# Hand-over from the output projection to the feed-forward: scratch for the squared and differenced activations, weight prefetch, and order of the split and weight-sum work

A Trainium2 kernel in raw Bass, reviewed for correctness before it was run.

## The reference

~~~python
import math
import jax, jax.numpy as jnp
from jax import lax
import numpy as np
D_MODEL = 1024
BATCH = 1
SEQ = 512
DEPTH = 1
DEC_BATCH = 8
DEC_SEQ = 8
PAST_LEN = 4096
PAGE_SIZE = 128
N_META = 16
D_LRU = 1024
LRU_BLOCKS = 16
LRU_BW = D_LRU // LRU_BLOCKS
LRU_CONV = 4
LRU_C = 8.0
ML_HEADS = 4
D_ML = 1024
ML_DH = D_ML // ML_HEADS
MLSTM_CHUNK = 64
D_FF = 2816
FFN_CONV = 3
N_IN = D_LRU + 4 * D_ML + 2 * ML_HEADS + 2 * D_MODEL
EPS = 1e-6
kernel_name = "hawk_mlstm_parallel_gated_convffn_step"
def rms_norm(x, g):
    xf = x.astype(jnp.float32)
    out = xf * lax.rsqrt(jnp.mean(xf * xf, axis=-1, keepdims=True) + EPS)
    return (out * g.astype(jnp.float32)).astype(x.dtype)
def causal_dwconv(u, buf, w, b):
    L = u.shape[1]
    W = w.shape[0]
    full = jnp.concatenate([buf.astype(u.dtype), u], axis=1)
    out = b + sum(full[:, j:j + L] * w[j] for j in range(W))
    return out, full[:, L:]
def rg_lru(x, h0, w_r, b_r, w_i, b_i, lam):
    B, L, C = x.shape
    xb = x.reshape(B, L, LRU_BLOCKS, LRU_BW)
    r = jax.nn.sigmoid(jnp.einsum('blnc,ncd->blnd', xb, w_r).reshape(B, L, C) + b_r)
    i = jax.nn.sigmoid(jnp.einsum('blnc,ncd->blnd', xb, w_i).reshape(B, L, C) + b_i)
    log_a = -LRU_C * r.astype(jnp.float32) * jax.nn.softplus(-lam.astype(jnp.float32))
    a = jnp.exp(log_a)
    inp = jnp.sqrt(-jnp.expm1(2.0 * log_a)) * (i * x).astype(jnp.float32)
    def step(h, t):
        a_t, u_t = t
        h = a_t * h + u_t
        return h, h
    h_last, hs = lax.scan(step, h0.astype(jnp.float32),
                          (jnp.swapaxes(a, 0, 1), jnp.swapaxes(inp, 0, 1)))
    return jnp.swapaxes(hs, 0, 1).astype(x.dtype), h_last
def mlstm_chunk(carry, inp):
    C, n, m = carry
    q, k, v, ig, lf = inp
    L = q.shape[2]
    b = jnp.cumsum(lf, axis=-1)
    causal = jnp.tril(jnp.ones((L, L), dtype=bool))
    dmat = jnp.where(causal, b[..., :, None] - b[..., None, :] + ig[..., None, :], -jnp.inf)
    inter = b + m[..., None]
    m_t = jnp.maximum(jnp.max(dmat, axis=-1), inter)
    w = jnp.exp(dmat - m_t[..., None])
    s = jnp.einsum('bhtd,bhsd->bhts', q, k) * w
    e_int = jnp.exp(inter - m_t)
    num = jnp.einsum('bhts,bhsv->bhtv', s, v) + e_int[..., None] * jnp.einsum('bhtd,bhdv->bhtv', q, C)
    den = jnp.sum(s, axis=-1) + e_int * jnp.einsum('bhtd,bhd->bht', q, n)
    h = num / jnp.maximum(jnp.abs(den), jnp.exp(-m_t))[..., None]
    bL = b[..., -1]
    g = bL[..., None] - b + ig
    m_new = jnp.maximum(bL + m, jnp.max(g, axis=-1))
    decay = jnp.exp(bL + m - m_new)
    wk = jnp.exp(g - m_new[..., None])
    C_new = decay[..., None, None] * C + jnp.einsum('bhs,bhsd,bhsv->bhdv', wk, k, v)
    n_new = decay[..., None] * n + jnp.einsum('bhs,bhsd->bhd', wk, k)
    return (C_new, n_new, m_new), h
def mlstm_seq(q, k, v, ig, lf, C, n, m, lead):
    B, H, Ltot, _ = q.shape
    carry = (C, n, m)
    outs = []
    if lead > 0:
        carry, h0 = mlstm_chunk(carry, (q[:, :, :lead], k[:, :, :lead], v[:, :, :lead],
                                        ig[:, :, :lead], lf[:, :, :lead]))
        outs.append(h0)
    T = Ltot - lead
    cs = math.gcd(T, MLSTM_CHUNK)
    nc = T // cs
    def to_chunks(a):
        a = a[:, :, lead:]
        a = a.reshape(a.shape[:2] + (nc, cs) + a.shape[3:])
        return jnp.moveaxis(a, 2, 0)
    carry, hs = lax.scan(mlstm_chunk, carry,
                         (to_chunks(q), to_chunks(k), to_chunks(v), to_chunks(ig), to_chunks(lf)))
    hs = jnp.moveaxis(hs, 0, 2).reshape(B, H, T, v.shape[-1])
    outs.append(hs)
    return jnp.concatenate(outs, axis=2), carry
def conv_ffn(xn, buf, w_up, cw, cb, w_down):
    up = xn @ w_up
    upc, new_buf = causal_dwconv(up, buf, cw, cb)
    val, gate = jnp.split(upc, 2, axis=-1)
    return (jax.nn.gelu(gate) * val) @ w_down, new_buf
def block(x, lead, st, lp):
    lru_conv_buf, lru_h, C, n, m, ffn_buf = st
    sdt = lru_h.dtype
    B, L, _ = x.shape
    xn = rms_norm(x, lp['norm1_g'])
    z = xn @ lp['w_in'] + lp['b_in']
    sizes = [D_LRU, D_ML, D_ML, D_ML, D_ML, ML_HEADS, ML_HEADS, D_MODEL]
    u, q, k, v, o, ipre, fpre, ga, gb = jnp.split(z, np.cumsum(sizes).tolist(), axis=-1)
    uc, new_lru_conv = causal_dwconv(u, lru_conv_buf, lp['lru_conv_w'], lp['lru_conv_b'])
    ha, new_lru_h = rg_lru(uc, lru_h, lp['lru_w_r'], lp['lru_b_r'], lp['lru_w_i'], lp['lru_b_i'], lp['lru_lambda'])
    def heads(a):
        return a.reshape(B, L, ML_HEADS, ML_DH).transpose(0, 2, 1, 3).astype(jnp.float32)
    qh = heads(q) * (ML_DH ** -0.5)
    kh = heads(k)
    vh = heads(v)
    ig = ipre.astype(jnp.float32).transpose(0, 2, 1)
    lf = jax.nn.log_sigmoid(fpre.astype(jnp.float32)).transpose(0, 2, 1)
    hb, (Cn, nn_, mn) = mlstm_seq(qh, kh, vh, ig, lf, C.astype(jnp.float32), n.astype(jnp.float32),
                                  m.astype(jnp.float32), lead)
    hb = hb.transpose(0, 2, 1, 3)
    hb = hb * lax.rsqrt(jnp.mean(hb * hb, axis=-1, keepdims=True) + EPS)
    hb = (hb.reshape(B, L, D_ML) * lp['mlstm_head_g'].astype(jnp.float32)).astype(x.dtype) * jax.nn.sigmoid(o)
    merged = jax.nn.sigmoid(ga) * (ha @ lp['w_branch_a']) + jax.nn.sigmoid(gb) * (hb @ lp['w_branch_b'])
    x = x + merged @ lp['w_out']
    f, new_ffn = conv_ffn(rms_norm(x, lp['norm2_g']), ffn_buf, lp['w_up'], lp['ffn_conv_w'],
                          lp['ffn_conv_b'], lp['w_down'])
    x = x + f
    return x, (new_lru_conv.astype(sdt), new_lru_h.astype(sdt), Cn.astype(sdt), nn_.astype(sdt),
               mn.astype(sdt), new_ffn.astype(sdt))
def setup_inputs(seed: int = 0) -> dict:
    key = jax.random.key(seed)
    ks = jax.random.split(key, 32)
    def nrm(k, shape, s):
        return jax.random.normal(k, shape, jnp.float32) * s
    f_off = D_LRU + 4 * D_ML + ML_HEADS
    b_in = nrm(ks[11], (DEPTH, N_IN), 0.01)
    b_in = b_in.at[:, f_off:f_off + ML_HEADS].add(jnp.linspace(3.0, 6.0, ML_HEADS))
    a0 = jax.random.uniform(ks[18], (DEPTH, D_LRU), jnp.float32, minval=0.9, maxval=0.999)
    s0 = a0 ** (1.0 / LRU_C)
    lru_lambda = jnp.log(s0) - jnp.log1p(-s0)
    return {
        "x_prompt": nrm(ks[0], (BATCH, SEQ, D_MODEL), 1.0),
        "x_sample": nrm(ks[1], (DEC_BATCH, DEC_SEQ, D_MODEL), 1.0),
        "state_lru_conv": nrm(ks[2], (DEPTH, DEC_BATCH, LRU_CONV - 1, D_LRU), 1.0),
        "state_lru_h": nrm(ks[3], (DEPTH, DEC_BATCH, D_LRU), 0.5),
        "state_mlstm_C": nrm(ks[4], (DEPTH, DEC_BATCH, ML_HEADS, ML_DH, ML_DH), 0.05),
        "state_mlstm_n": nrm(ks[5], (DEPTH, DEC_BATCH, ML_HEADS, ML_DH), 0.05),
        "state_mlstm_m": nrm(ks[6], (DEPTH, DEC_BATCH, ML_HEADS), 1.0),
        "state_ffn_conv": nrm(ks[7], (DEPTH, DEC_BATCH, FFN_CONV - 1, 2 * D_FF), 1.0),
        "meta_tokens": nrm(ks[8], (N_META, D_MODEL), 1.0),
        "norm1_g": 1.0 + nrm(ks[9], (DEPTH, D_MODEL), 0.02),
        "w_in": nrm(ks[10], (DEPTH, D_MODEL, N_IN), D_MODEL ** -0.5),
        "b_in": b_in,
        "lru_conv_w": nrm(ks[12], (DEPTH, LRU_CONV, D_LRU), LRU_CONV ** -0.5),
        "lru_conv_b": nrm(ks[13], (DEPTH, D_LRU), 0.01),
        "lru_w_r": nrm(ks[14], (DEPTH, LRU_BLOCKS, LRU_BW, LRU_BW), LRU_BW ** -0.5),
        "lru_b_r": nrm(ks[15], (DEPTH, D_LRU), 0.01),
        "lru_w_i": nrm(ks[16], (DEPTH, LRU_BLOCKS, LRU_BW, LRU_BW), LRU_BW ** -0.5),
        "lru_b_i": nrm(ks[17], (DEPTH, D_LRU), 0.01),
        "lru_lambda": lru_lambda,
        "mlstm_head_g": 1.0 + nrm(ks[19], (DEPTH, D_ML), 0.02),
        "w_branch_a": nrm(ks[20], (DEPTH, D_LRU, D_MODEL), D_LRU ** -0.5),
        "w_branch_b": nrm(ks[21], (DEPTH, D_ML, D_MODEL), D_ML ** -0.5),
        "w_out": nrm(ks[22], (DEPTH, D_MODEL, D_MODEL), D_MODEL ** -0.5),
        "norm2_g": 1.0 + nrm(ks[23], (DEPTH, D_MODEL), 0.02),
        "w_up": nrm(ks[24], (DEPTH, D_MODEL, 2 * D_FF), D_MODEL ** -0.5),
        "ffn_conv_w": nrm(ks[25], (DEPTH, FFN_CONV, 2 * D_FF), FFN_CONV ** -0.5),
        "ffn_conv_b": nrm(ks[26], (DEPTH, 2 * D_FF), 0.01),
        "w_down": nrm(ks[27], (DEPTH, D_FF, D_MODEL), D_FF ** -0.5),
        "final_g": 1.0 + nrm(ks[28], (D_MODEL,), 0.02),
    }
def reference(x_prompt, x_sample, state_lru_conv, state_lru_h, state_mlstm_C, state_mlstm_n,
              state_mlstm_m, state_ffn_conv, meta_tokens, norm1_g, w_in, b_in, lru_conv_w, lru_conv_b,
              lru_w_r, lru_b_r, lru_w_i, lru_b_i, lru_lambda, mlstm_head_g, w_branch_a, w_branch_b,
              w_out, norm2_g, w_up, ffn_conv_w, ffn_conv_b, w_down, final_g):
    dt = x_prompt.dtype
    bp = x_prompt.shape[0]
    meta = jnp.broadcast_to(meta_tokens[None].astype(dt), (bp, N_META, D_MODEL))
    xp = jnp.concatenate([meta, x_prompt], axis=1)
    xs = x_sample
    new_p = []
    new_s = []
    for l in range(DEPTH):
        lp = {
            'norm1_g': norm1_g[l], 'w_in': w_in[l], 'b_in': b_in[l],
            'lru_conv_w': lru_conv_w[l], 'lru_conv_b': lru_conv_b[l],
            'lru_w_r': lru_w_r[l], 'lru_b_r': lru_b_r[l], 'lru_w_i': lru_w_i[l], 'lru_b_i': lru_b_i[l],
            'lru_lambda': lru_lambda[l], 'mlstm_head_g': mlstm_head_g[l],
            'w_branch_a': w_branch_a[l], 'w_branch_b': w_branch_b[l], 'w_out': w_out[l],
            'norm2_g': norm2_g[l], 'w_up': w_up[l], 'ffn_conv_w': ffn_conv_w[l],
            'ffn_conv_b': ffn_conv_b[l], 'w_down': w_down[l],
        }
        zero = (jnp.zeros((bp, LRU_CONV - 1, D_LRU), dt), jnp.zeros((bp, D_LRU), dt),
                jnp.zeros((bp, ML_HEADS, ML_DH, ML_DH), dt), jnp.zeros((bp, ML_HEADS, ML_DH), dt),
                jnp.zeros((bp, ML_HEADS), dt), jnp.zeros((bp, FFN_CONV - 1, 2 * D_FF), dt))
        xp, sp = block(xp, N_META, zero, lp)
        xs, ss = block(xs, 0, (state_lru_conv[l], state_lru_h[l], state_mlstm_C[l], state_mlstm_n[l],
                               state_mlstm_m[l], state_ffn_conv[l]), lp)
        new_p.append(sp)
        new_s.append(ss)
    def stk(lst, i):
        return jnp.stack([t[i] for t in lst], axis=0)
    y_prompt = rms_norm(xp[:, N_META:], final_g)
    y_sample = rms_norm(xs, final_g)
    return (y_prompt, y_sample,
            stk(new_p, 0), stk(new_p, 1), stk(new_p, 2), stk(new_p, 3), stk(new_p, 4), stk(new_p, 5),
            stk(new_s, 0), stk(new_s, 1), stk(new_s, 2), stk(new_s, 3), stk(new_s, 4), stk(new_s, 5))
_drawn_inputs = setup_inputs
def setup_inputs(seed=0):
    import zlib
    import numpy as np
    out = dict(_drawn_inputs(seed))
    spreads = {}
    factors = {'state_mlstm_n': 3.005,
     'lru_b_r': 23.396,
     'lru_b_i': 8.0,
     'mlstm_head_g': 8.0,
     'norm2_g': 2.866,
     'ffn_conv_b': 7.805,
     'final_g': 7.474}
    for name, (base, spread) in spreads.items():
        noise = np.random.default_rng([zlib.crc32(name.encode()), seed]).standard_normal(out[name].shape)
        drawn = base * np.exp(spread * noise) if base else spread * noise
        out[name] = __import__('jax').numpy.asarray(drawn.astype(out[name].dtype))
    for name, factor in factors.items():
        out[name] = (out[name] * factor).astype(out[name].dtype)
    return out
~~~

## The kernel before

This version passed the check below.

Parts that the change does not touch are left out, as marked.

~~~python
import numpy as np
import concourse.bass as bass
from concourse import mybir
from contextlib import ExitStack
F32 = mybir.dt.float32
F32R = mybir.dt.float32r
ALU = mybir.AluOpType
ACT = mybir.ActivationFunctionType
AX = mybir.AxisListType
ds = bass.ds
D = 1024
P = 128
KT = D // P
SEQ, META = 512, 16
TP = SEQ + META
NB, LS = 8, 8
T = TP + NB * LS
M0 = META - 2
HALF = M0 + 2 * P
BEGIN = 512 - HALF
HALF_D = T // 2
TD = T - META
TT = -(-T // P)
LAST = T - (TT - 1) * P
TAIL = LAST - NB * LS
NS = NB + 1
HEADS, DH = 4, 256
LW, FW = 4, 3
FF = 2816
UPT = 2 * FF // P
HK = FF // P // 2
BW = 64
EPS = 1e-6
LRU_C = 8.0
LSE_TERMS = 8
LSE_MID = 3
NEG = -1.0e30
D_MAX = 1.0e22
COL_I = D + 4 * D
COL_F = COL_I + HEADS
COL_GA = COL_F + HEADS
COL_GB = COL_GA + D
C_N1, C_N2, C_BIN, C_BGA, C_BGB, C_CW, C_CB, C_BR, C_BI = 0, 8, 16, 56, 64, 72, 104, 112, 120
C_LAM, C_HG, C_H0 = 128, 136, 144
C_NS, C_FCB, C_FG = 256, 320, 364
C_FCW = (384, 384 + UPT, 512)
C_LC = (640, 768)
C_FC = 896
NROW = 15
COL_GROUPS = ((0, 8), (8, NROW))
ROWS = [128, 80, 116, 88, 44, 96, 96] + [88] * 8
B_GATE, B_U, B_GA, B_HEAD0, B_WA = 0, 1, 9, 17, 25
B_HEAD = B_WA
B_GB = B_HEAD + 8 * HEADS
B_WB = B_GB + 8
B_OUT = B_WB + 8
B_FFN = B_OUT + 8
T_COLS = 0
T_XN = 1
XN = 16
T_COLS2 = T_XN + XN
T_U = T_COLS2 + 2
T_GA = T_U + 8
T_HEAD0 = T_GA + 8
RAW = 2
SPLIT = 2 * P
GATE_W = 32 + HEADS
# ... lines 68 to 70 left out
PARTS = (1, 2, 0, 3)
TILES, T_NEXT = {}, T_HEAD0
for h_ in range(-1, HEADS):
# ... lines 74 to 77 left out
    if h_ < 0:
        T_WA = T_NEXT
        T_NEXT += 8
LRU_TURN = (4, 6, 9, 11, 13, 15, 17, 19)
LRU_EXP = (5, 7, 10, 12, 14, 16, 18, 20)
LRU_ROOT = (6, 8, 12, 14, 16, 18, 21, 21)
LRU_SPLIT = (7, 9, 13, 15, 17, 19, 22, 23)
LRU_SWAP = (0, 6, 7, 9, 12, 14, 16, 18)
U0 = LW - 1
US = U0 + TP
UGR = LW - 1 + LS
UW = US + UGR * NB
UN = UW - (LW - 1)
UH = UN // 2
# ... lines 92 to 97 left out
TW = TT * P
PAIR = 2 * LS
VW = DH + 1
VE = DH + 2
SPILL = (2, 6, 7)
# ... lines 103 to 110 left out
ORDER = (0, 2, 4, 6, 1, 3, 5, 7)
NKW, NZ = TT + 2, TT + NB
C_SLOTS = NB
# ... lines 114 to 116 left out
T_WB = T_NEXT
T_OUT = T_WB + 8
T_FFN = T_OUT + 8
FC_SET = P // 18
FC = -(-UPT // FC_SET)
TB = 4 * T
SLOT = 4 * HK * P
WS = P + 16
LINE = 256
SHIFT = 192
UP0 = FW - 1
US0 = UP0 + SEQ
UG = FW - 1 + LS
UW_F = US0 + UG * NS
CV_N = SEQ + UG * NB
NPAIR = UPT // 2
QK = KT // 2
QN = QK * P
QT = (TD + 2) // 2 + 1
QS = T - QT - M0
UH_F = SEQ + UP0 - QS
GROUP, LAG, GROUPS = 4, 5, 6
RING = 7
# ... lines 140 to 169 left out
PIECES = tuple(weight_order())
UNIT = {key: n for n, key in enumerate(PIECES)}
DOWN = tuple(key for key in PIECES if key[0] == "D")
DOWN_AT = {key: n for n, key in enumerate(DOWN)}
QUARTER = {"B11": 0, "B21": 1, "T1": 2, "B22": 3, "T3": 4}
X_FIRST = {"B11": 1, "T3": 2}
X_LATER = {"T1": 1, "B21": 2, "T2": 3, "B22": 4, "T4": 5}
def x_count(op, k):
    return 2 * k + X_FIRST[op] if op in X_FIRST else 2 * QK + 5 * k + X_LATER[op]
FINAL = 8 * (GROUPS - 2)
PE_ONCE = {name: n + 1 for n, name in enumerate(("rms_turned", "gate_psum", "gate_summed", "lc_done", "gt_done", "n_turned", "ssum_done", "fc_done"))}
ACT_ONCE = {name: n + 1 for n, name in enumerate(("rms_copied", "lam_exp", "gate_copied", "gate_evicted", "gate_exp", "lc_ready", "guard_ready", "n_ready", "frms", "fc_evicted"))}
# ... lines 182 to 185 left out
SPLIT_BY_DVE = ()
SPLIT_AT = {key: n + 1 for n, key in enumerate(key for key in PIECES if key[0] not in SPLIT_BY_DVE)}
# ... lines 188 to 234 left out
ADDED = numbered(key for key in sum_order() if key[0] != "C21")
SCALED = numbered(sum_order())
READY = numbered(key for key in sum_order() if key[0] in ("C21", "C22"))
WEIGHT_SUM = numbered(weight_sum_order())
COPIED = numbered(copy_order())
TAPPED = numbered(tap_order())
# ... lines 241 to 269 left out
def hybrid_layer(nc, a, o):
    w_in, b_in = a["w_in"][0], a["b_in"][0]
    ctx = ExitStack()
    with ctx:
# ... lines 274 to 276 left out
        def sem(name):
            return ctx.enter_context(nc.semaphore(name))
# ... lines 279 to 283 left out
        SB_HEAD = 6 * TB + 10272 + 640
# ... lines 285 to 303 left out
        SB = SB_HEAD
# ... lines 305 to 358 left out
        ph = sb("p_hi", [P, P], o_h + 2 * SB, F32R)
        ql = sb("q_lo", [P, 2, T], o_h + 2 * SB, F32R)
        spill_at = o_c + SPILL[0] * TB
        vh = sb("v_hi", [P, 4, VE], spill_at, F32R)
        ch = sb("c_hi", [P, 2, VE], spill_at + 4128, F32R)
        cl = sb("c_lo", [P, 2, VE], spill_at + 6208, F32R)
        kl = sb("k_lo", [P, DH], spill_at + 8288, F32R)
        qh = [sb(f"q_hi{n}", [P, 2, P], spill_at + 9312 + 1024 * n, F32R) for n in range(2)]
        assert 9312 + 2048 <= (SPILL[2] - SPILL[0]) * TB
        n_rows = sb("n_rows", [72, P], end[0] + 1024)
        mask = sb("mask", [P, 2, P], end[5])
        gbs = sb("sig_gb", [P, 8, T], o_h)
        mh = shifted("mh", o_h + SB + LINE - 96)
        ml = shifted("ml", o_h + SB + LINE - 96 + 8 * TB)
        fst = [sb(f"f_stage{s}", [P, 5, QN], o_h + 20 * QN * s) for s in range(2)]
        xsq = sb("x_sq", [P, T - M0], o_h + 20 * QN)
        xsum = sb("x_sum", [P, QK, QT], o_h + 20 * QN + TB)
        xdiff = sb("x_diff", [P, QT], o_h + 20 * QN + TB + 4 * QK * QT)
        rrow = sb("rms_row", [P, T], o_h + 81632)
        flast = sb("f_last", [P, UPT, 18], o_h + 81632)
        xfour = sb("x_four", [P, QT], o_h + 81632 + TB)
        rbc = sb("rstd", [P, T - M0], o_p + 512 * NROW + 1024 + 1024 + 8 * TW + 1312 - 1024)
        fout = sb("f_out", [18 * FC_SET, FC, P], o_c + 3 * TB)
        gh = [sb(f"gh{s}", [P, GROUP, TD], o_h + SB + LINE - 96 + 8 * GROUP * TD * s, F32R) for s in range(2)]
        gl = [sb(f"gl{s}", [P, GROUP, TD], o_h + SB + LINE - 96 + 8 * GROUP * TD * s + 4 * GROUP * TD, F32R) for s in range(2)]
        f_ring = 8 * QK * WS
        ring_at = [o_h + 63200 + f_ring * s if s < 4 else f_ring * (s - 4) for s in range(RING)]
        fhi = [sb(f"f_hi{s}", [P, QK * WS], ring_at[s], F32R) for s in range(RING)]
        flo = [sb(f"f_lo{s}", [P, QK * WS], ring_at[s] + 4 * QK * WS, F32R) for s in range(RING)]
        r = f_ring * (RING - 4)
        up = sb("up", [P, 2, UW_F], r)
        r += 8 * UW_F
        s_one, s_two, s_five = sb("sum_one", [P, QT], r), sb("sum_two", [P, QT], r + 1184), sb("part_five", [P, QT], r + 2 * 1184)
        r += 3 * 1184
        val_taps = sb("val_taps", [P, CV_N + 4], r)
        r += 4 * CV_N + 32
        later_sum = {op: sb(f"weight_sum_{op}", [P, QN], r + 4 * QN * n) for n, op in enumerate(("T2", "T4"))}
        r += 8 * QN + 1760
        dst = [sb(f"d_stage{s}", [P, QN], r + 4 * QN * s) for s in range(2)]
        r += 8 * QN
        x_ops = ("B11", "T3", "B21", "T1", "T2", "T4", "B22")
        x_at = [r + 4 * QK * QT * n for n in range(12)] + [o_h + 40 * QN, o_p + 512 * NROW + 1024]
        assert x_at[11] + 4 * QK * QT <= o_b
        fxh = {op: sb(f"fx_{op}", [P, QK, QT], x_at[2 * n], F32R) for n, op in enumerate(x_ops)}
        fxl = {op: sb(f"fx_{op}_lo", [P, QK, QT], x_at[2 * n + 1], F32R) for n, op in enumerate(x_ops)}
        o_fin = r
        whi3 = sb("whi_third", [P, HK * P], o_p - 2 * SLOT - 64, F32R)
        wlo3 = sb("wlo_third", [P, HK * P], o_p - SLOT - 64, F32R)
        gate_in_w = stage[:, 0, D + 296:D + 296 + 8 * KT].rearrange("p (k c) -> p k c", c=8)
        gate_z = sb("gate_z", [P, T], o_b + 7 * TB)
        def by_halves(ap):
            return ap.rearrange("p (h t) -> p h t", h=2)
        def gate_rows_of(ap, j):
            return bass.AP(ap.tensor, ap.offset + 32 * j, [ap.ap[0], [HEADS, 2], [1, HEADS]])
        def spaced(w):
            return w[:, 0:KT * WS].rearrange("p (k m) -> p k m", m=WS)[:, :, 0:P]
        def packed(ap):
            return ap.rearrange("p (k m) -> p k m", m=P)
        def piece(key):
            if key[0] == "D":
                return dst[DOWN_AT[key] % 2][:, 0:P * group_size(key[1])]
            if key[0] in ("T2", "T4"):
                return later_sum[key[0]][:, :] if key[1] else fst[0][:, ("T2", "T4").index(key[0])]
            return fst[key[1] % 2][:, QUARTER[key[0]]]
        def blocks_of(key):
            return group_size(key[1]) if key[0] == "D" else QK
        def in_blocks(w, key):
            kn = blocks_of(key)
            return w[:, 0:kn * WS].rearrange("p (k m) -> p k m", m=WS)[:, :, 0:P]
        FIN = META + TW
# ... lines 429 to 459 left out
        adram = nc.dram_tensor("decay_rows", [HEADS, TW], F32, kind="Internal").ap()
        xdram = nc.dram_tensor("x_turned", [P, 8 * T], F32, kind="Internal").ap()
        rdram = nc.dram_tensor("rms_rows", [TW], F32, kind="Internal").ap()
        hdram = nc.dram_tensor("head_rows", [DH, TW], F32, kind="Internal").ap()
        kdram, vdram = (nc.dram_tensor(n_, [TW, DH], F32, kind="Internal").ap() for n_ in ("key_rows", "value_rows"))
        mdram = nc.dram_tensor("merged_rows", [P, SPILL[2] - SPILL[0], T - M0], F32, kind="Internal").ap()
        ydram = nc.dram_tensor("out_rows", [TD, D], F32, kind="Internal").ap()
        edram = nc.dram_tensor("inter_rows", [HEADS, T], F32, kind="Internal").ap()
        ring = ctx.enter_context(nc.psum_tensor("ring", [P, 2, 2, 512], F32))
        bank = ctx.enter_context(nc.psum_tensor("bank", [P, 4, 512], F32))
        wide = [ring[:, s].rearrange("p h t -> p (h t)") for s in range(2)]
        def X(n):
            return bank[:, n % 2, 272:272 + P]
        def Y(n):
            return bank[:, n % 2, 0:VE]
        def NU(n):
            return bank[:, n % 2, 400:432]
        ZP = bank[:, 2:4, 0:VE]
        by = bank[:, 2]
        def bank2(s):
            return bank[:, 2 * s:2 * s + 2].rearrange("p h t -> p (h t)")
        def of(z, t0=0, t1=T):
            return z[:, BEGIN + t0:BEGIN + t1]
        def of_down(z, t0, t1=T):
            return z[:, 512 - HALF_D + t0:512 - HALF_D + t1]
        def of_first(z, t0=0, t1=T):
            return z[:, SPLIT + t0:SPLIT + t1]
        def ring_bank(n):
            return ring[:, n % 4 // 2, n % 2]
        def turned(n):
            if n < 8:
                return ring_bank(n // 2)[:, SPLIT * (n % 2):SPLIT * (n % 2) + SPLIT]
            return ring_bank(n)[:, 0:T - SPLIT]
        def first_z(g):
            return bank2(g)[:, SPLIT - BEGIN:] if g < RAW else wide[(T_U + g) % 2]
        def halves(m0):
            return (m0, HALF), (HALF, T)
        pool_ = bank[:, :, :].rearrange("p h t -> p (h t)")
        cv = (val_taps[:, 0:CV_N], pool_[:, 0:CV_N])
        sample_product = pool_[:, CV_N:CV_N + TD - SEQ]
        acc_a = (bank[:, 2, 0:QT], bank[:, 3, 0:QT])
        acc_b, acc_c = ring[:, 0, 0, 0:QT], ring[:, 0, 1, 0:QT]
        def acc(i, op):
            return {"B21": acc_b, "T1": acc_c, "B22": acc_c}[op] if op in ("B21", "T1", "B22") else acc_a[i % 2]
        def down_out(g, m):
            if g < GROUPS - 2:
                return wide[1]
            return (wide[1], wide[0], bank2(1), wide[1], wide[0], bank2(1), wide[0], wide[1])[m]
        late_ring = wide
        def final(i):
            return bank[:, i, 0:2 * P] if i < 4 else late_ring[1][:, 0:2 * P]
        fsum = late_ring[0][:, 0:2], late_ring[0][:, 512:512 + TT - 2]
        CUT = META + 2 * P
# ... lines 513 to 523 left out
        rinv_done, xs_act, xs_dve, x_rescaled = sem("rinv_done"), sem("xs_act"), sem("xs_dve"), sem("x_rescaled")
        rms_done, x_sq = sem("rms_done"), sem("x_sq")
        gate_sel_ready = sem("gate_sel_ready")
        rates, gate_abs, gates_ready = sem("rates"), sem("gate_abs"), sem("gates_ready")
# ... lines 528 to 550 left out
        hb_hi, hb_lo, m_done, m_hi, m_lo = (
            sem("hb_hi"), sem("hb_lo"), sem("m_done"), sem("m_hi"), sem("m_lo"))
        xsq_done, sq_added, x2_hi, x2_lo, x2_sum = (
            sem("xsq_done"), sem("sq_added"), sem("x2_hi"), sem("x2_lo"), sem("x2_sum"))
        d_loaded, t_done, part_copied = [sem("d_loaded0"), sem("d_loaded1")], sem("t_done"), sem("part_copied")
        sum_added, sum_scaled, val_conv, hist_done = sem("sum_added"), sem("sum_scaled"), sem("val_conv"), sem("hist_done")
# ... lines 557 to 575 left out
        def _(sp):
# ... lines 577 to 764 left out
            for h in range(HEADS):
                for n in range(2 if h else 3, 8):
                    if h and n == 3:
                        store_heads(h - 1)
                    elif h and n == 4:
                        load_heads(h - 1)
                    if h + 1 == HEADS and n in (5, 6):
# ... lines 772 to 836 left out
                                 w_up.rearrange("(k p) m -> p k m", p=P)[:, :, c0:c0 + P]).then_inc(pair_loaded[i % 2], 16)
            def load_down(g, m):
                n = DOWN_AT["D", g, m]
                if n >= 2:
                    sp.wait_ge(piece_split, split_done(*DOWN[n - 2]))
                sp.dma_start(dst[n % 2][:, 0:P * group_size(g)].rearrange("p (k m) -> p k m", m=P),
                             w_down.rearrange("(k p) m -> p k m", p=P)[:, GROUP * g:GROUP * g + group_size(g), P * m:P * m + P]
                             ).then_inc(d_loaded[n % 2], 16)
            for f in range(8):
                if f == 4:
                    sp.wait_ge(m_done, 8)
                    load_pair(0)
                b = B_OUT + f
                sp.wait_ge(w_lo, b - 1)
                load(b, b % 2, a["w_out"][0], slice(P * f, P * f + P))
            sp.wait_ge(sq_added, 8)
            sp.wait_ge(x2_lo, x_count("B22", QK - 1))
            load_pair(1)
            for i in range(1, NPAIR):
                d = down_at(i + 1)
                if d:
                    load_down(*d)
                if i + 1 < NPAIR:
                    load_pair(i + 1)
                if d:
                    load_down(d[0], d[1] + 1)
            sp.wait_ge(n_out, 32)
            for key in DOWN[FINAL:]:
                load_down(key[1], key[2])
            def fc_store(j):
                def blocks(rows_):
                    c = rows_.rearrange("r (ft c) -> r ft c", c=P)
# ... lines 869 to 977 left out
        def _(act):
            st = Chain(act, act_step)
            def hi(b, slot, n, t, loaded):
                act.wait_ge(w_loaded[slot], loaded)
                if t is not None:
                    act.wait_ge(tile_done, t)
                act.activation(spaced(whi[:, slot]), packed(stage[:, slot, 0:n]), ACT.Copy).then_inc(w_hi, 1)
            def loads_of(b):
                return 16 * ((b + 1) // 2)
            def past():
# ... lines 988 to 1011 left out
            def rms_of(i):
                n = P if i < TT - 1 else LAST
                if i in (1, 2):
                    act.wait_ge(x_sq, i)
                act.activation(rms[0:n, i:i + 1], ss[0:n, i:i + 1], ACT.Sqrt, scale=1.0 / D,
                               bias=eps[0:n]).then_inc(rms_done, 1)
# ... lines 1018 to 1062 left out
            xn_high(11)
            act.wait_ge(w_loaded[1], loads_of(3))
            act.activation(spaced(whi3), packed(stage[:, 1, 0:D]), ACT.Copy).then_inc(w_hi, 1)
            x_copy(11)
# ... lines 1067 to 1073 left out
            act.wait_ge(pe_once, PE_ONCE["rms_turned"])
            act.activation(rms_rows[:, :], bank[0:TT, 0, 0:P], ACT.Copy).then_inc(act_once, 1)
            for n in range(2):
                act.wait_ge(tile_evicted, T_COLS2 + n)
# ... lines 1078 to 1184 left out
            act.wait_ge(pe_once, PE_ONCE["gate_psum"])
            act.activation(by_halves(gate_z[:, :]), bank[:, 2:4, 0:T // 2], ACT.Copy).then_inc(act_once, 1)
            for g in range(RAW, 31):
                lru_period(g)
# ... lines 1189 to 1202 left out
                elif g == 24:
                    act.wait_ge(pe_once, PE_ONCE["lc_done"])
                    st(act.activation(conv_out[:, :], bank2(0)[0:27, :], ACT.Copy))
                    act.activation(h_out[:, :], bank2(1)[0:72, 0:P], ACT.Copy).then_inc(act_once, 1)
            act.wait_ge(pe_once, PE_ONCE["gt_done"])
            act.activation(guard, bank[:, 3, 0:4 * TT], ACT.Exp, scale=-1.0).then_inc(act_once, 1)
            spread(0)
            def squares(h, c):
# ... lines 1211 to 1239 left out
            for h in range(HEADS):
                for n in range(8):
                    if n == 0:
                        prob_hi(h, 0)
                    elif n < 4:
                        state_hi(h, n - 1)
                        prob_hi(h, n)
# ... lines 1247 to 1263 left out
            for f in (6, 7):
                act.wait_ge(head_done, 2 * (HEADS - 1) + f - 5)
                hb_split(f)
            hi(B_WB + 1, (B_WB + 1) % 2, D, T_WB, loads_of(B_WB + 1))
            def wb_pair(i):
                for j in range(2):
                    f = 2 * i + j
                    if not isinstance(i, int) or f:
                        hi(B_WB + f + 1, (B_WB + j + 1) % 2, D, T_WB + f, 16 * i + loads_of(B_WB + j + 1))
                    act.wait_ge(m_done, f + 1)
                    past()
# ... lines 1275 to 1279 left out
            with act.Fori(2, 4) as i:
                wb_pair(i)
            def piece_hi(n):
                key = PIECES[n]
                op, i = key[0], key[1]
                if op == "D":
                    d = DOWN_AT[key]
                    act.wait_ge(d_loaded[d % 2], 16 * (d // 2 + 1))
                elif op[0] == "T":
                    act.wait_ge(t_done, WEIGHT_SUM[op, i])
                else:
                    act.wait_ge(pair_loaded[i % 2], pair_in(i))
                if n >= RING:
                    act.wait_ge(tile_done, unit_done(*PIECES[n - RING]))
                act.activation(in_blocks(fhi[n % RING], key), packed(piece(key)), ACT.Copy).then_inc(piece_rounded, 1)
            def ahead(*key):
                if UNIT[key] + RING < len(PIECES):
                    piece_hi(UNIT[key] + RING)
            def gain(f):
                return cols[:, C_N2 + f:C_N2 + f + 1]
            def x_high(op, k, in_, f=None):
                act.activation(fxh[op][:, k], in_, ACT.Copy, scale=1.0 if f is None else gain(f)).then_inc(x2_hi, 1)
            act.wait_ge(m_lo, 8)
            for f in range(8):
                b, t, k_ = B_OUT + f, T_OUT + f, f % QK
                if f < 7:
                    hi(b + 1, (b + 1) % 2, D, t, loads_of(b + 1))
                act.wait_ge(tile_evicted, t + 1)
                one, two = resid[:, f, M0:M0 + QT], resid[:, f, T - QT:]
                if f < QK:
                    x_high("B11", k_, one, f)
                    act.activation(xsum[:, k_], two, ACT.Copy, scale=gain(f))
                    act.wait_ge(x2_sum, f + 1)
                    x_high("T3", k_, xdiff[:, :], f)
                else:
                    n = QK + 3 * k_
                    act.wait_ge(x2_sum, n + 1)
                    x_high("T1", k_, xsum[:, k_])
                    x_high("B21", k_, one, f)
                    act.wait_ge(x2_sum, n + 2)
                    x_high("T2", k_, xdiff[:, :])
                if f:
                    act.wait_ge(sq_added, f)
                act.activation(xsq[:, :], resid[:, f, M0:], ACT.Square).then_inc(xsq_done, 1)
                if f >= QK:
                    act.wait_ge(x2_sum, n + 3)
                    x_high("B22", k_, xfour[:, :])
                    x_high("T4", k_, two, f)
                if f == 4:
                    piece_hi(0)
                elif f == 5:
                    piece_hi(1)
                    piece_hi(2)
                elif f == 6:
                    piece_hi(3)
                    act.activation(misc[:, 205:206], eps, ACT.Sqrt)
                    act.wait_ge(w_lo, B_FFN)
                    piece_hi(4)
                    piece_hi(5)
            act.wait_ge(pe_once, PE_ONCE["ssum_done"])
            act.activation(rbc[:, :], of(wide[1], M0), ACT.Sqrt, scale=1.0 / D, bias=eps).then_inc(act_once, 1)
            piece_hi(6)
            hist = cols[:, C_FC:C_FC + P * NB].rearrange("p (b c) -> p b c", c=P)
            def history(i, j):
                ft = i + UPT // 2 * j
                if i:
                    act.wait_ge(gate_conv if j else val_conv, i)
                act.activation(grouped(up[:, j, US0:UW_F - UG], UG)[:, :, 0:FW - 1], hist[:, :, ft:ft + UPT + 1:UPT], ACT.Copy
                               ).then_inc(hist_done, 1)
            def part_one(i):
                act.wait_ge(tile_done, unit_done("B11", i))
                if i:
                    act.wait_ge(sum_added, ADDED["C11", i - 1])
                act.activation(s_one[:, 0:QS], acc(i, "B11")[:, 0:QS], ACT.Copy).then_inc(part_copied, 1)
            def part_five(i):
                act.wait_ge(tile_done, unit_done("T1", i))
                if i:
                    act.wait_ge(sum_added, ADDED["C22", i - 1])
                act.activation(s_five[:, :], acc(i, "T1"), ACT.Copy).then_inc(part_copied, 1)
            def part_two(i):
                act.wait_ge(tile_done, unit_done("T2", i))
                if i:
                    act.wait_ge(sum_added, ADDED["C12", i - 1])
                act.activation(s_two[:, 0:QS], acc(i, "T2")[:, 0:QS], ACT.Copy).then_inc(part_copied, 1)
            def first_tap(i, j):
                ft = i + UPT // 2 * j
# ... lines 1366 to 1385 left out
            for i in range(NPAIR):
# ... lines 1387 to 1397 left out
                if d:
                    ahead("D", *d)
                ahead("T1", i)
                ahead("B21", i)
                ahead("T2", i)
                if i:
                    product_hi(i - 1)
                if d:
                    ahead("D", d[0], d[1] + 1)
                ahead("B22", i)
                ahead("T3", i)
                if i:
# ... lines 1410 to 1466 left out
        def _(dve):
# ... lines 1468 to 1471 left out
            def square_tile(i, count):
# ... lines 1473 to 1475 left out
                if count:
                    dve.wait_ge(x_sq, count)
                stt(out=x_scaled[i][0:n, :], in0=x_tok[0:n, i], scalar=1.0, in1=x_tok[0:n, i], op0=ALU.mult,
                    op1=ALU.mult, accum_out=ss[0:n, i:i + 1]).then_inc(x_sq, 1)
            def invert(i):
                n = P if i < TT - 1 else LAST
                dve.wait_ge(rms_done, i + 1)
                dve.reciprocal(rinv[0:n, i:i + 1], rms[0:n, i:i + 1]).then_inc(rinv_done, 1)
            def scale_tile(i, c0, c1):
                n = P if i < TT - 1 else LAST
                dve.wait_ge(rinv_done, i + 1)
                if i < TT - 1:
                    dve.wait_ge(x_sq, i)
                ts(x_scaled[i][0:n, c0:c1], x_tok[0:n, i, c0:c1], rinv[0:n, i:i + 1], None, ALU.mult).then_inc(xs_dve, 1)
            def xn_low(n):
# ... lines 1491 to 1546 left out
            def lru_rates():
                L_ = cols[:, C_LAM:C_LAM + 8]
                mul_add(lam[0], L_, -1.0, L_, ALU.mult, ALU.max).then_inc(rates, 1)
            def lru_rates_rest():
                L_ = cols[:, C_LAM:C_LAM + 8]
# ... lines 1552 to 1640 left out
            def gates_inter():
                A, M = yy, s4
# ... lines 1643 to 1740 left out
            for h in range(HEADS):
# ... lines 1742 to 1777 left out
                for c in range(TT):
# ... lines 1779 to 1811 left out
                    def update_sample(idx):
                        dve.wait_ge(z_done, kap + idx + 2)
                        C, col = state(h, idx).rearrange("p i v -> p (i v)"), TP + LS * ORDER[idx] + LS - 1
                        mul_add(C, C, ebc[:, col:col + 1], bank[:, idx % 4]).then_inc(z_evicted, 1)
                    def y_evict():
                        dve.wait_ge(y_done, n + 1)
# ... lines 1818 to 1889 left out
                    for j in range(2):
# ... lines 1891 to 1893 left out
                        dve.wait_ge(c_out[4 + j], 16 * (HEADS - 1))
                        st(mul_add(hb[:, f, M0:N0], bank2(j)[:, M0:N0], gcol, so[s][:, j, M0:N0], ALU.mult, ALU.mult))
                        st.wait()
                        mul_add(grouped(hb[:, f, N0:T], PAIR), late_pairs(bank2(j)[:, N0:TW]), gcol,
                                grouped(so[s][:, j, N0:T], PAIR), ALU.mult, ALU.mult).then_inc(head_done, 1)
            for f in range(2, 8):
# ... lines 1900 to 1928 left out
            with dve.Fori(3, 4) as i:
                wb_pair(i)
            dve.wait_ge(tile_evicted, T_OUT)
            def weight_sums(i):
                dve.wait_ge(pair_loaded[i % 2], pair_in(i))
                w = fst[i % 2]
                tt(w[:, 4], w[:, 3], w[:, 2], ALU.subtract).then_inc(t_done, 1)
                tt(w[:, 2], w[:, 2], w[:, 0], ALU.subtract).then_inc(t_done, 1)
            def weight_sum_two(i):
                w = fst[i % 2]
                dve.wait_ge(t_done, WEIGHT_SUM["T1", i])
                if i == 0:
                    dve.wait_ge(piece_split, split_done("B11", 0))
                elif i == 1:
                    dve.wait_ge(tile_done, T_OUT + 8)
                else:
                    dve.wait_ge(piece_split, split_done("T2", i - 1))
                tt(piece(("T2", i)), w[:, 2], w[:, 3], ALU.subtract).then_inc(t_done, 1)
            def weight_sum_four(i):
                dve.wait_ge(t_done, WEIGHT_SUM["T2", i])
                if i == 0:
                    dve.wait_ge(piece_split, split_done("B21", 0))
                elif i > 1:
                    dve.wait_ge(piece_split, split_done("T4", i - 1))
                tt(piece(("T4", i)), fst[i % 2][:, 1], piece(("T2", i)), ALU.add).then_inc(t_done, 1)
            def gain(f):
                return cols[:, C_N2 + f:C_N2 + f + 1]
            def halves_of(f):
                return resid[:, f, M0:M0 + QT], resid[:, f, T - QT:]
            def x_low(op, k, in_, f=None):
                dve.wait_ge(x2_hi, x_count(op, k))
                if f is None:
                    tt(fxl[op][:, k], in_, fxh[op][:, k].bitcast(F32), ALU.subtract).then_inc(x2_lo, 1)
                else:
                    mul_add(fxl[op][:, k], in_, gain(f), fxh[op][:, k].bitcast(F32), ALU.mult, ALU.subtract).then_inc(x2_lo, 1)
            st(dve.memset(rbc[:, :], 0.0))
            for f in range(8):
                t, k_ = T_OUT + f, f % QK
                one, two = halves_of(f)
                dve.wait_ge(x_rescaled, f + 1)
                dve.wait_ge(tile_done, t + 1)
                tt(resid[:, f, M0:], of(wide[t % 2], M0), resid[:, f, M0:], ALU.add).then_inc(tile_evicted, 1)
                dve.wait_ge(tile_evicted, t + 1)
                if f < QK:
                    tt(xdiff[:, :], one, two, ALU.subtract).then_inc(x2_sum, 1)
                    x_low("B11", k_, one, f)
                    x_low("T3", k_, xdiff[:, :], f)
                else:
                    n = QK + 3 * k_
                    dve.wait_ge(x2_hi, x_count("T3", k_))
                    mul_add(xsum[:, k_], two, gain(f), xsum[:, k_]).then_inc(x2_sum, 1)
                    dve.wait_ge(x2_sum, n + 1)
                    mul_add(xdiff[:, :], halves_of(k_)[0], gain(k_), xsum[:, k_], ALU.mult, ALU.subtract).then_inc(x2_sum, 1)
                    x_low("T1", k_, xsum[:, k_])
                    x_low("B21", k_, one, f)
                    dve.wait_ge(x2_sum, n + 2)
                    mul_add(xfour[:, :], one, gain(f), xdiff[:, :]).then_inc(x2_sum, 1)
                    x_low("T2", k_, xdiff[:, :])
                dve.wait_ge(xsq_done, f + 1)
                if f:
                    dve.wait_ge(sq_added, f)
                else:
                    st.wait()
                tt(rbc[:, :], rbc[:, :], xsq[:, :], ALU.add).then_inc(sq_added, 1)
                if f >= QK:
                    dve.wait_ge(x2_sum, n + 3)
                    x_low("B22", k_, xfour[:, :])
                    x_low("T4", k_, two, f)
                if f < 6:
                    rescale(f + 2)
                if f == 4:
                    weight_sums(0)
                elif f == 6:
                    weight_sum_two(0)
            weight_sum_four(0)
            def inverse_rms():
                dve.wait_ge(sq_added, 8)
                dve.wait_ge(act_once, ACT_ONCE["frms"])
                st(dve.reciprocal(rbc[:, :], rbc[:, :]))
                st.wait()
            def accumulate(m):
                dve.wait_ge(fin_sq, m + 1)
                if m > 1:
                    dve.wait_ge(fin_acc, m - 1)
                tt(facc[:, META:T], facc[:, META:T], fsq[1 + m % 2][:, META:T], ALU.add).then_inc(fin_acc, 1)
            rtwo = rbc[:, QS:]
            def weight_low(*key):
                n = UNIT[key]
                dve.wait_ge(piece_rounded, rounded(*key))
                tt(in_blocks(flo[n % RING], key), packed(piece(key)), in_blocks(fhi[n % RING], key).bitcast(F32), ALU.subtract
# ... lines 2019 to 2034 left out
            def sum_one_two(i):
                c = acc(i, "B22")[:, 0:QS]
                dve.wait_ge(part_copied, COPIED["P2", i])
                dve.wait_ge(tile_done, unit_done("B22", i))
                tt(c, s_two[:, 0:QS], c, ALU.add).then_inc(sum_added, 1)
                dve.wait_ge(sum_added, ADDED["C12", i])
# ... lines 2041 to 2043 left out
            def second_half(i, j, z):
                st(tt(up[:, j, QS:US0], z[:, 0:UH_F], rtwo[:, 0:UH_F], ALU.mult))
                ins = tt(sample_rows(up[:, j])[:, :, FW - 1:], grouped(z[:, UH_F:QT], LS), grouped(rtwo[:, UH_F:QT], LS),
                         ALU.mult)
                ins.then_inc(sum_scaled, 1)
# ... lines 2049 to 2085 left out
            for i in range(NPAIR):
                d = down_at(i)
                if i:
                    other_taps(i - 1, 1)
                    weight_sum_four(i)
                if i + 1 < NPAIR:
                    weight_sums(i + 1)
# ... lines 2093 to 2096 left out
                if i + 1 < NPAIR:
                    weight_sum_two(i + 1)
                if i:
                    other_taps(i - 1, 0)
# ... lines 2101 to 2154 left out
        def _(pe):
# ... lines 2156 to 2250 left out
            pe.wait_ge(rms_done, TT)
            pe.transpose(bank[0:TT, 0, 0:P], rms, ident[:, :]).then_inc(pe_once, 1)
            for kk in range(KT):
                if kk == KT - 1:
# ... lines 2255 to 2276 left out
            def lru_gates(p):
# ... lines 2278 to 2292 left out
                A, B = slice(0, BW), slice(BW, P)
# ... lines 2294 to 2325 left out
            for f in range(8):
                t = T_WA + f
                gemm(B_WA + f, t, (B_WA + f) % 2, t % 2, KT, hh, hl, None if f else lambda kk: pe.wait_ge(lru_lo_, kk + 1))
                if f == 0:
                    pe.wait_ge(lru_sig, 8)
                    for m in range(8):
                        pe.transpose(bank2(0)[0:27, P * m:P * m + P], ulast[:, m, :], ident[:, :])
                    pe.transpose(bank2(1)[0:72, 0:P], stage[:, 0, D + 224:D + 224 + 72], ident[:, :]).then_inc(pe_once, 1)
                elif f == 6:
                    pe.wait_ge(gates_ready, 1)
# ... lines 2336 to 2490 left out
            def up_product(op, i, first):
# ... lines 2492 to 2494 left out
                for kk in range(QK):
                    if i == 0:
                        pe.wait_ge(x2_lo, x_count(op, kk))
                    for m, (w_, x_) in enumerate(((w, fxh[op]), (w, fxl[op]), (l, fxh[op]))):
                        last = pe.matmul(z[:, 0:QT], w_[:, kk * WS:kk * WS + P], x_[:, kk], start=first and kk == 0 and m == 0,
# ... lines 2500 to 2514 left out
            for i in range(NPAIR):
# ... lines 2516 to 2530 left out
                else:
                    pe.wait_ge(tile_evicted, T_OUT + 8)
                up_product("T1", i, True)
                if i:
                    pe.wait_ge(sum_scaled, SCALED["C11", i - 1])
                    pe.wait_ge(sum_scaled, SCALED["C22", i - 1])
                else:
                    pe.wait_ge(tile_evicted, T_OUT + 8)
                up_product("B21", i, True)
                if i == 0:
                    pe.wait_ge(sq_added, 8)
                    for t0, t1 in halves(M0):
                        last = pe.matmul(of(wide[1], t0, t1), ones[:, :], rbc[:, t0 - M0:t1 - M0], start=True, stop=True)
# ... lines 2544 to 2607 left out
_INS = ["x_prompt", "x_sample", "state_lru_conv", "state_lru_h", "state_mlstm_C", "state_mlstm_n",
# ... lines 2609 to 2611 left out
_OUTS = [("y_prompt", (1, SEQ, D)), ("y_sample", (NB, LS, D)),
# ... lines 2613 to 2616 left out
def kernel(**inputs):
# ... lines 2618 to 2621 left out
    for name in _INS:
        x = np.ascontiguousarray(inputs[name])
        arrays[f"in_{name}"] = x
        a[name] = nc.dram_tensor(f"in_{name}", x.shape, mybir.dt.from_np(x.dtype), kind="ExternalInput").ap()
    for name, shape in _OUTS:
        o[name] = nc.dram_tensor(f"out_{name}", shape, F32, kind="ExternalOutput").ap()
# ... lines 2628 to 2631 left out
~~~

## The change

The change shortens the gap between the output projection and the first feed-forward products. The squares and differences of the residual move to idle PSUM banks, and the running sum moves into the slot that later holds the low half of operand T1. The second staging buffer is then free, so the second pair of up-weights can load without waiting for the norm. Output-projection weights are rounded one tile further ahead, and the first Strassen-style weight sums and the seventh weight piece are produced earlier.

~~~diff
--- before.py
+++ after.py
@@ -370,11 +370,8 @@
         gbs = sb("sig_gb", [P, 8, T], o_h)
         mh = shifted("mh", o_h + SB + LINE - 96)
         ml = shifted("ml", o_h + SB + LINE - 96 + 8 * TB)
         fst = [sb(f"f_stage{s}", [P, 5, QN], o_h + 20 * QN * s) for s in range(2)]
-        xsq = sb("x_sq", [P, T - M0], o_h + 20 * QN)
-        xsum = sb("x_sum", [P, QK, QT], o_h + 20 * QN + TB)
-        xdiff = sb("x_diff", [P, QT], o_h + 20 * QN + TB + 4 * QK * QT)
         rrow = sb("rms_row", [P, T], o_h + 81632)
         flast = sb("f_last", [P, UPT, 18], o_h + 81632)
         xfour = sb("x_four", [P, QT], o_h + 81632 + TB)
         rbc = sb("rstd", [P, T - M0], o_p + 512 * NROW + 1024 + 1024 + 8 * TW + 1312 - 1024)
@@ -400,8 +397,9 @@
         x_at = [r + 4 * QK * QT * n for n in range(12)] + [o_h + 40 * QN, o_p + 512 * NROW + 1024]
         assert x_at[11] + 4 * QK * QT <= o_b
         fxh = {op: sb(f"fx_{op}", [P, QK, QT], x_at[2 * n], F32R) for n, op in enumerate(x_ops)}
         fxl = {op: sb(f"fx_{op}_lo", [P, QK, QT], x_at[2 * n + 1], F32R) for n, op in enumerate(x_ops)}
+        xsum = sb("x_sum", [P, QK, QT], x_at[2 * x_ops.index("T1") + 1])
         o_fin = r
         whi3 = sb("whi_third", [P, HK * P], o_p - 2 * SLOT - 64, F32R)
         wlo3 = sb("wlo_third", [P, HK * P], o_p - SLOT - 64, F32R)
         gate_in_w = stage[:, 0, D + 296:D + 296 + 8 * KT].rearrange("p (k c) -> p k c", c=8)
@@ -477,8 +475,9 @@
         ZP = bank[:, 2:4, 0:VE]
         by = bank[:, 2]
         def bank2(s):
             return bank[:, 2 * s:2 * s + 2].rearrange("p h t -> p (h t)")
+        xsq, xdiff = bank2(0)[:, 0:T - M0], bank[:, 3, 0:QT]
         def of(z, t0=0, t1=T):
             return z[:, BEGIN + t0:BEGIN + t1]
         def of_down(z, t0, t1=T):
             return z[:, 512 - HALF_D + t0:512 - HALF_D + t1]
@@ -848,10 +847,8 @@
                     load_pair(0)
                 b = B_OUT + f
                 sp.wait_ge(w_lo, b - 1)
                 load(b, b % 2, a["w_out"][0], slice(P * f, P * f + P))
-            sp.wait_ge(sq_added, 8)
-            sp.wait_ge(x2_lo, x_count("B22", QK - 1))
             load_pair(1)
             for i in range(1, NPAIR):
                 d = down_at(i + 1)
                 if d:
@@ -1299,12 +1296,13 @@
                 return cols[:, C_N2 + f:C_N2 + f + 1]
             def x_high(op, k, in_, f=None):
                 act.activation(fxh[op][:, k], in_, ACT.Copy, scale=1.0 if f is None else gain(f)).then_inc(x2_hi, 1)
             act.wait_ge(m_lo, 8)
+            hi(B_OUT + 1, (B_OUT + 1) % 2, D, T_OUT, loads_of(B_OUT + 1))
             for f in range(8):
                 b, t, k_ = B_OUT + f, T_OUT + f, f % QK
-                if f < 7:
-                    hi(b + 1, (b + 1) % 2, D, t, loads_of(b + 1))
+                if f < 6:
+                    hi(b + 2, b % 2, D, t + 1, loads_of(b + 2))
                 act.wait_ge(tile_evicted, t + 1)
                 one, two = resid[:, f, M0:M0 + QT], resid[:, f, T - QT:]
                 if f < QK:
                     x_high("B11", k_, one, f)
@@ -1335,11 +1333,11 @@
                     act.activation(misc[:, 205:206], eps, ACT.Sqrt)
                     act.wait_ge(w_lo, B_FFN)
                     piece_hi(4)
                     piece_hi(5)
+            piece_hi(6)
             act.wait_ge(pe_once, PE_ONCE["ssum_done"])
             act.activation(rbc[:, :], of(wide[1], M0), ACT.Sqrt, scale=1.0 / D, bias=eps).then_inc(act_once, 1)
-            piece_hi(6)
             hist = cols[:, C_FC:C_FC + P * NB].rearrange("p (b c) -> p b c", c=P)
             def history(i, j):
                 ft = i + UPT // 2 * j
                 if i:
@@ -1980,11 +1978,11 @@
                     dve.wait_ge(x2_sum, n + 1)
                     mul_add(xdiff[:, :], halves_of(k_)[0], gain(k_), xsum[:, k_], ALU.mult, ALU.subtract).then_inc(x2_sum, 1)
                     x_low("T1", k_, xsum[:, k_])
                     x_low("B21", k_, one, f)
+                    x_low("T2", k_, xdiff[:, :])
                     dve.wait_ge(x2_sum, n + 2)
                     mul_add(xfour[:, :], one, gain(f), xdiff[:, :]).then_inc(x2_sum, 1)
-                    x_low("T2", k_, xdiff[:, :])
                 dve.wait_ge(xsq_done, f + 1)
                 if f:
                     dve.wait_ge(sq_added, f)
                 else:
@@ -1997,11 +1995,12 @@
                 if f < 6:
                     rescale(f + 2)
                 if f == 4:
                     weight_sums(0)
+                elif f == 5:
+                    weight_sum_two(0)
                 elif f == 6:
-                    weight_sum_two(0)
-            weight_sum_four(0)
+                    weight_sum_four(0)
             def inverse_rms():
                 dve.wait_ge(sq_added, 8)
                 dve.wait_ge(act_once, ACT_ONCE["frms"])
                 st(dve.reciprocal(rbc[:, :], rbc[:, :]))
~~~

## The check

The check is the build for the chip, then a run in the instruction-level simulator with its race detector on. The run must end, and the outputs must be finite and agree with the reference within bounds. The ways it can end:

A. it passes
B. a data race: two accesses to the same memory (SBUF, PSUM or DRAM) that nothing orders, a PSUM bank conflict among them
C. a semaphore race: a wait that different increments can meet, or an increment or clear that is not ordered with a wait and can change what the wait sees
D. deadlock or hang: instructions wait on each other for ever, whether the build finds the cycle, the simulator stops, or the run times out
E. NaN or inf turns up in an output or on the way
F. wrong values: finite, but they differ from the reference by more than the check allows
G. a read of memory that was never written or still holds another tile's data, or an access out of bounds
H. the build refuses the kernel: no space, an operand or instruction that the hardware rules do not allow, or a check of the builder such as low-precision accumulation
I. the chip stops the program with an error

## The review, before the run

**`xsum` over `fxl["T1"]` (the place that deserves the least trust).**
- Both are `[P, QK, QT]` at `x_at[7]`, bytes 67040 to 71680. ACT writes slice k at f = k, and DVE updates it at f = 4 + k after `x_count("T3", k)`.
- `x_low("T1", k_, xsum[:, k_])` then works in place, element for element. It first waits for ACT's read through `x2_hi`.
- The `xdiff` `mul_add` reads the slice just before, on the same engine. `weight_sums` already has that write-after-read: it reads `w[:, 2]`, then overwrites it with no wait. Nothing reads the slice as `xsum` afterwards.
- The region is now written from f = 0 instead of f = 4. ACT has passed `m_lo` 8 and `tile_evicted` T_OUT+1, so every T_WB matmul is complete.
- Buffers needed for all eight output tiles could not overlap it before either, since T1 was written there at f = 4. The omitted allocations prevent full closure for anything live only during f = 0 to 3.

**`xsq` in `bank2(0)[:, 0:578]`.** ACT writes it, DVE reads it after `xsq_done`, and the next write waits on `sq_added`. The projection accumulates in `wide`, which is `ring`. The first up products use bank 2, or `ring[:, 0]`. The gate convolution reuses banks 0 and 1 only on values DVE scales after `inverse_rms`, so after the last `rbc` addition.

**`xdiff` in bank 3.**
- For f < 4, DVE writes it, ACT reads it for T3, and DVE reads it only after `x2_hi`.
- For f ≥ 4, leaving `xfour` ahead of `x_low("T2")` would have let DVE and ACT read one bank together. The Trainium skill's PSUM page counts even read against read as a collision. The new order puts DVE's wait for ACT's T2 first; meanwhile `x_low` for T1 and B21 touches only SBUF.
- While DVE forms `xfour`, ACT is at most in `xsq`, in banks 0 and 1.
- `x_low("T2")` no longer follows `wait_ge(x2_sum, n + 2)` directly, but ACT's T2 increment already depends on it.
- PE reaches bank 3 with pair 1, after B22 of pair 0 has waited for its last low half, which follows the last `xdiff` read.

**PSUM operand rules.** Each VectorE instruction has at most one PSUM tensor input, all are fp32, and GpSimd is not shown touching either buffer.

**Counts.** `x2_lo` keeps the order T1, B21, T2, B22, T4, so `x_count` holds. `x2_sum` stays 4 + 3·4. `t_done` keeps T3, T1, T2, T4 for pair 0.

**Weight lookahead.** `hi` runs once for B_OUT+1, then for +2 to +7 at f = 0 to 5: seven in total, as before. At f, `hi(b + 2, b % 2, D, t + 1, ...)` waits for `tile_done` ≥ T_OUT+f+1, so the slot's old user, tile f, is finished. The matching load needs `w_lo` ≥ b+1, which tile f also needed.

**Deadlock.**
- DVE at the end of f = 5 waits for the split of B11. Its rounding is at ACT f = 4.
- Even if the splitter must finish the low half of B_OUT+7 first, `hi(B_OUT+7)` is at ACT f = 5 and needs only tile 5. Tile 5 needs the eviction at f = 3.
- `weight_sum_four(0)` at f = 6 needs the split of B21, rounded at the end of ACT f = 5. No cycle forms.
- ACT's `piece_hi(6)`, B11 of pair 1, needs `load_pair(1)`, which no longer waits for the norm.

**Ring slot 6.** It covers bytes 9216 to 13824, perhaps staging and stationary weights. ACT has already waited for `w_lo` ≥ B_FFN and, at f = 7, `tile_evicted` T_OUT+8, so the `ssum_done` wait is not needed for it.

**Early `load_pair(1)`.** `fst[1]` spans `o_h`+10240 to +20480. The earlier occupant `gbs` is dead after the `m_done` 8 wait at f = 4, and `x_at[12]` starts at +20480. `load_down` has no wait for its first two pieces, but `LAG` and `FINAL` put it around pair 5, behind waits on earlier splits.

**Numerics.** Same fp32 expressions, only relocated.

Chances: A 86%, B 6%, C 1%, D 3%, E 0.5%, F 1.5%, G 1%, H 1%, I 0%.

Forecast: A.

## The result

The version passed the check. It also gave the right result on a Trainium2 chip.

## An earlier try

An earlier version of this change failed with a data race:

~~~text
PsumBankConflict: PSUM bank conflict (core 0): DVE READ(bank) and the earlier Activation READ(bank) both use PSUM bank 7, partitions 0-31, and nothing orders them: the earlier instruction is Activation instruction #409 and engine DVE is only synchronized with Activation instructions through #408. Two engines may not access one 2048-byte PSUM bank within the same 32-partition quadrant at the same time, reads included and whether or not their bytes overlap (here partitions 0-127 on Activation and 0-127 on DVE): the bank is one single-ported RAM per partition and the hardware does not arbitrate. On trn2 the NEFF runs to completion and NRT reports TRAINIUM_NC_ERROR_TYPE_PSUM_COLLISION (NRT_EXEC_COMPLETED_WITH_ERR, code 1004), a colliding read can return corrupted data and a colliding Activation or DVE write is mostly dropped; measured for every pairing of a PE write, an Activation read or write and a DVE read or write in one block, clean across quadrants and across banks. Order the two with a semaphore wait, or put them on different banks. (neuron-cc's scheduler fences such pairs, in a pass concourse does not run; Tile serializes the accesses to each PSUM bank.)
[cut]
~~~

From that version to this one:

~~~diff
--- before.py
+++ after.py
@@ -1973,21 +1973,21 @@
                     x_low("T3", k_, xdiff[:, :], f)
                 else:
                     n = QK + 3 * k_
                     dve.wait_ge(x2_hi, x_count("T3", k_))
                     mul_add(xsum[:, k_], two, gain(f), xsum[:, k_]).then_inc(x2_sum, 1)
                     dve.wait_ge(x2_sum, n + 1)
                     mul_add(xdiff[:, :], halves_of(k_)[0], gain(k_), xsum[:, k_], ALU.mult, ALU.subtract).then_inc(x2_sum, 1)
                     x_low("T1", k_, xsum[:, k_])
                     x_low("B21", k_, one, f)
+                    x_low("T2", k_, xdiff[:, :])
                     dve.wait_ge(x2_sum, n + 2)
                     mul_add(xfour[:, :], one, gain(f), xdiff[:, :]).then_inc(x2_sum, 1)
-                    x_low("T2", k_, xdiff[:, :])
                 dve.wait_ge(xsq_done, f + 1)
                 if f:
                     dve.wait_ge(sq_added, f)
                 else:
                     st.wait()
                 tt(rbc[:, :], rbc[:, :], xsq[:, :], ALU.add).then_inc(sq_added, 1)
                 if f >= QK:
                     dve.wait_ge(x2_sum, n + 3)
                     x_low("B22", k_, xfour[:, :])
~~~

## Which parts matter

Each of these was run through the same check:

- the change without its part at lines 374 to 376 (from `xsq = sb("x_sq", [P, T - M0], o_h + 20 * QN)`) of the kernel before: passed the check

## Why

**`xdiff` in PSUM, read by two engines.** `xdiff` is now `bank[:, 3, 0:QT]`, 290 fp32, which fits one bank. For f of 4 and above, DVE writes it. ACT reads it in `x_high("T2", k_, xdiff[:, :])`, and DVE reads it for `xfour` and in `x_low("T2", ...)`.

In SBUF, two reads at once were harmless, and the kernel before passed with `xfour` computed first. With the buffer in PSUM, the earlier try kept that order and failed. DVE and Activation both read PSUM bank 7, and DVE was synchronized only up to the Activation instruction before the reader.

This fits the code. ACT issues T1, B21, T2, and DVE had waited only up to B21. `bank[:, 3]` is bank 7 if `ring` holds the first four banks. The message names no line, so the match is an inference, but the single-line move is the whole difference between the two versions.

Now `x_low("T2", ...)` comes first. Its `dve.wait_ge(x2_hi, x_count(op, k))` holds DVE until ACT has finished its read. It no longer follows `dve.wait_ge(x2_sum, n + 2)`, yet the write is still covered, because ACT waits for that same count before the T2 read. While DVE forms `xfour`, ACT can only be writing `xsq` or waiting.

For f below 4, DVE writes `xdiff`, ACT reads it for T3, and DVE reads it only in `x_low("T3", ...)`, after ACT's increment. The next write follows on DVE.

**`xsq` in `bank2(0)`.** T - M0 is 578, so it runs from the first bank of `bank` into the second. DVE waits `xsq_done` before its add. ACT waits `sq_added` before it writes again. Neither buffer shares a bank with the other. Had `xdiff` been put in one of the first two banks, DVE's `xfour` read could have met ACT's `xsq` write (not run).

**`xsum` over `fxl["T1"]`.** Both have the same shape and start at `x_at[7]`. DVE reads slice k for `xdiff` first, and only then runs `x_low("T1", k_, xsum[:, k_])`, which writes over it element for element. That step also waits for ACT's T1 read. Exchanging the two DVE steps would feed the low part into `xdiff` (not run).

**Early `load_pair(1)`.** The three scratch buffers used to lie inside `fst[1]`, from `o_h` + 10240 to + 20480, hence the two SP waits that were removed. All three have left that range, and `gbs` there is covered by the earlier `sp.wait_ge(m_done, 8)`. One buffer left behind could have met the DMA (not run).

The run without the part at lines 374 to 376 does not test this. It only puts the old declarations back. The later assignments rebind all three names, so the old addresses go unused, and the pass shows that leftover declarations do no harm.

**Weight lookahead.** Each `hi` has the `tile_done` condition it had before. In the loop it now stands just before `act.wait_ge(tile_evicted, t + 1)`, which already implies that condition. `hi` runs once ahead of the loop and six times in it, seven as before.

**Counts.** `x2_sum` ends at 4 + 3·4 = 16, as before. DVE's `x_low` order T1, B21, T2, B22, T4 is unchanged and is the order ACT increments in, so `x_count` is still valid. `piece_hi(6)` has n below `RING` = 7, so it waits for no ring slot; ACT has passed `tile_evicted` T_OUT + 8 by then.

**Not settled.** `weight_order`, `unit_done` and other users of the reused addresses are left out above. For those, the pass is the evidence. No run shows whether the change saved time.

## On a chip

Little is left open here, since this version also gave the right result on a Trainium2 chip. A PSUM collision depends on two accesses overlapping in time: the Trainium skill's page "PSUM — Partial Sum Buffer" says near-edge overlaps can return wrong data without the error being raised. The ordering through `x2_hi`, rather than one clean chip run, is therefore what shows that these two reads are kept apart.

## The review in hindsight

The review was right. The deciding step was "leaving `xfour` ahead of `x_low("T2")` would have let DVE and ACT read one bank together". The earlier try failed in just that way, on a read against a read. The review also closed the follow-up doubt, that `x_low("T2")` lost its direct `x2_sum` wait, by going through ACT's increment.

Its least-trusted place was the `xsum` overlay, whereas the only failure shown lay in the bank that holds `xdiff`.

At least two statements are firmer than the printed code allows: for B11, "Its rounding is at ACT f = 4", and that B21 is "rounded at the end of ACT f = 5". The order of `PIECES` is left out. The conclusion survives without them, provided pieces 0 to 5 are all of pair 0, B11 is among pieces 0 to 2 and ahead of pair 0's T2, B21 is among pieces 0 to 5 and ahead of pair 0's T4, and that T4 is not among pieces 0 to 2. ACT rounds those pieces by its f = 5 and its f = 6, and nothing else ACT is shown to do up to there needs the DVE step that waits for them.

## What to carry to other kernels

When a scratch buffer moves from SBUF to PSUM, list its readers again as well as its writers, and the other users of its bank: two engines reading one bank and quadrant need an order that SBUF did not require. Sometimes a wait that already exists can supply that order if the consumer carrying it is moved ahead of the unguarded read, as with `x_low("T2")` here. Check then that the moved instruction still has its own producer covered, directly or through the other engine's wait.
